# Sample-key staging buffer and ordering of the first FFN weight splits against the sample attention output

A Trainium2 kernel in Tile, reviewed for correctness before it was run.

## The reference

~~~python
import jax, jax.numpy as jnp
from jax import lax
import numpy as np
D_MODEL = 1024
BATCH = 1
SEQ = 512
DEPTH = 2
DEC_BATCH = 1
DEC_SEQ = 32
PAST_LEN = 512
CHUNK = 64
N_EVEN = (DEPTH + 1) // 2
N_ODD = DEPTH // 2
MIX_WIDTH = D_MODEL
SB_WIDTH = MIX_WIDTH // 2
SB_HEAD_DIM = 64
N_SB_HEADS = SB_WIDTH // SB_HEAD_DIM
SB_SCALE = SB_HEAD_DIM ** -0.5
Q_BLOCK = 128
D_RNN = MIX_WIDTH // 2
N_LRU_BLOCKS = 8
LRU_BLOCK = D_RNN // N_LRU_BLOCKS
CONV_W = 4
LRU_C = 8.0
IN_WIDTH = 3 * SB_WIDTH + 2 * D_RNN
POOL_WINDOWS = (2, 4, 8, 16)
N_POOL_GROUPS = len(POOL_WINDOWS)
POOL_GROUP = D_MODEL // N_POOL_GROUPS
POOL_BUF = max(POOL_WINDOWS) - 1
D_FF = -(-8 * D_MODEL // (3 * 256)) * 256
EPS = 1e-6
kernel_name = "stickbreak_rglru_pool_streaming_step"
def rmsnorm(x, g):
    xf = x.astype(jnp.float32)
    y = xf * lax.rsqrt(jnp.mean(xf * xf, axis=-1, keepdims=True) + EPS)
    return (y * g.astype(jnp.float32)).astype(x.dtype)
def swiglu(x, w_gate, w_up, w_down):
    return (jax.nn.silu(x @ w_gate) * (x @ w_up)) @ w_down
def sb_block(q, k, v, q_pos, k_pos):
    z = jnp.einsum('bqhd,bkhd->bhqk', q, k).astype(jnp.float32) * SB_SCALE
    before = (k_pos[None, :] < q_pos[:, None])[None, None]
    log_not = jnp.where(before, jax.nn.log_sigmoid(-z), 0.0)
    between = lax.cumsum(log_not, axis=3, reverse=True) - log_not
    w = jnp.where(before, jnp.exp(jax.nn.log_sigmoid(z) + between), 0.0)
    return jnp.einsum('bhqk,bkhd->bqhd', w.astype(v.dtype), v)
def sb_prompt(q, k, v):
    b, s = q.shape[0], q.shape[1]
    nb = s // Q_BLOCK
    qb = q.reshape(b, nb, Q_BLOCK, N_SB_HEADS, SB_HEAD_DIM).swapaxes(0, 1)
    pos_b = jnp.arange(s).reshape(nb, Q_BLOCK)
    k_pos = jnp.arange(s)
    out = lax.map(lambda a: sb_block(a[0], k, v, a[1], k_pos), (qb, pos_b))
    return out.swapaxes(0, 1).reshape(b, s, N_SB_HEADS, SB_HEAD_DIM)
def causal_conv(u, buf, w, b):
    t = u.shape[1]
    up = jnp.concatenate([buf.astype(u.dtype), u], axis=1)
    y = b + sum(up[:, i:i + t] * w[i] for i in range(CONV_W))
    return y, up[:, -(CONV_W - 1):]
def rg_lru(u, h0, rg_w, rg_b, ig_w, ig_b, lam):
    b, t, _ = u.shape
    ub = u.reshape(b, t, N_LRU_BLOCKS, LRU_BLOCK)
    r = jax.nn.sigmoid(jnp.einsum('btnc,ncd->btnd', ub, rg_w).reshape(b, t, D_RNN) + rg_b)
    i = jax.nn.sigmoid(jnp.einsum('btnc,ncd->btnd', ub, ig_w).reshape(b, t, D_RNN) + ig_b)
    log_a = (-LRU_C * r * jax.nn.softplus(-lam)).astype(jnp.float32)
    a = jnp.exp(log_a)
    x_in = jnp.sqrt(-jnp.expm1(2.0 * log_a)) * (i * u).astype(jnp.float32)
    def combine(left, right):
        a1, b1 = left
        a2, b2 = right
        return a1 * a2, a2 * b1 + b2
    a_cum, h_zero = lax.associative_scan(combine, (a, x_in), axis=1)
    h = h_zero + a_cum * h0[:, None].astype(jnp.float32)
    return h.astype(u.dtype), h[:, -1].astype(u.dtype)
def hybrid_mixer(xn, past_k, past_v, h0, conv_buf, w_in, conv_w, conv_b, rg_w, rg_b, ig_w, ig_b, lam, w_out):
    b, t, _ = xn.shape
    proj = xn @ w_in
    q, k, v, u, g = jnp.split(proj, [SB_WIDTH, 2 * SB_WIDTH, 3 * SB_WIDTH, 3 * SB_WIDTH + D_RNN], axis=-1)
    q = q.reshape(b, t, N_SB_HEADS, SB_HEAD_DIM)
    k = k.reshape(b, t, N_SB_HEADS, SB_HEAD_DIM)
    v = v.reshape(b, t, N_SB_HEADS, SB_HEAD_DIM)
    if past_k is None:
        attn = sb_prompt(q, k, v)
    else:
        p = past_k.shape[1]
        k_all = jnp.concatenate([past_k.astype(k.dtype), k], axis=1)
        v_all = jnp.concatenate([past_v.astype(v.dtype), v], axis=1)
        attn = sb_block(q, k_all, v_all, p + jnp.arange(t), jnp.arange(p + t))
    uc, conv_new = causal_conv(u, conv_buf, conv_w, conv_b)
    h, h_last = rg_lru(uc, h0, rg_w, rg_b, ig_w, ig_b, lam)
    lru_out = h * jax.nn.gelu(g)
    y = jnp.concatenate([attn.reshape(b, t, SB_WIDTH), lru_out], axis=-1) @ w_out
    return y.astype(xn.dtype), k, v, h_last, conv_new
def pool_mixer(xn, buf, start_pos, pool_w, pool_scale):
    b, t, _ = xn.shape
    xcat = jnp.concatenate([buf.astype(xn.dtype), xn], axis=1)
    xf = xcat.astype(jnp.float32)
    cs = jnp.concatenate([jnp.zeros((b, 1, D_MODEL), jnp.float32), jnp.cumsum(xf, axis=1)], axis=1)
    pos = start_pos + jnp.arange(t)
    outs = []
    for gi, win in enumerate(POOL_WINDOWS):
        sl = slice(gi * POOL_GROUP, (gi + 1) * POOL_GROUP)
        end = cs[:, POOL_BUF + 1:POOL_BUF + 1 + t, sl]
        begin = cs[:, POOL_BUF + 1 - win:POOL_BUF + 1 - win + t, sl]
        cnt = jnp.minimum(win, pos + 1).astype(jnp.float32)[None, :, None]
        outs.append((end - begin) / cnt - xf[:, POOL_BUF:, sl])
    d = jnp.stack(outs, axis=2)
    y = jnp.einsum('btgc,gcd->btgd', d, pool_w.astype(jnp.float32)).reshape(b, t, D_MODEL)
    y = y * pool_scale.astype(jnp.float32)
    return y.astype(xn.dtype), xcat[:, -POOL_BUF:]
def trunk(x, past_k, past_v, h0, conv0, pool0, start_pos,
          hyb_w_in, hyb_conv_w, hyb_conv_b, hyb_rg_w, hyb_rg_b, hyb_ig_w, hyb_ig_b, hyb_lambda, hyb_w_out,
          pool_w, pool_scale, norm_mix, norm_ffn, ffn_gate, ffn_up, ffn_down, norm_final):
    ks, vs, hs, cs, ps = [], [], [], [], []
    for layer in range(DEPTH):
        j = layer // 2
        xn = rmsnorm(x, norm_mix[layer])
        if layer % 2 == 0:
            pk = None if past_k is None else past_k[j]
            pv = None if past_v is None else past_v[j]
            y, k_new, v_new, h_new, c_new = hybrid_mixer(
                xn, pk, pv, h0[j], conv0[j], hyb_w_in[j], hyb_conv_w[j], hyb_conv_b[j],
                hyb_rg_w[j], hyb_rg_b[j], hyb_ig_w[j], hyb_ig_b[j], hyb_lambda[j], hyb_w_out[j])
            ks.append(k_new)
            vs.append(v_new)
            hs.append(h_new)
            cs.append(c_new)
        else:
            y, p_new = pool_mixer(xn, pool0[j], start_pos, pool_w[j], pool_scale[j])
            ps.append(p_new)
        x = x + y
        x = x + swiglu(rmsnorm(x, norm_ffn[layer]), ffn_gate[layer], ffn_up[layer], ffn_down[layer]).astype(x.dtype)
    return (rmsnorm(x, norm_final), jnp.stack(ks), jnp.stack(vs), jnp.stack(hs), jnp.stack(cs), jnp.stack(ps))
def setup_inputs(seed: int = 0) -> dict:
    key = jax.random.key(seed)
    ks = jax.random.split(key, 32)
    def nrm(k, shape, scale=1.0):
        return jax.random.normal(k, shape, jnp.float32) * scale
    a0 = jax.random.uniform(ks[14], (N_EVEN, D_RNN), jnp.float32, minval=0.9, maxval=0.999) ** (1.0 / LRU_C)
    return {
        "x_prompt": nrm(ks[0], (BATCH, SEQ, D_MODEL)),
        "x_sample": nrm(ks[1], (DEC_BATCH, DEC_SEQ, D_MODEL)),
        "cache_sb_k": nrm(ks[2], (N_EVEN, DEC_BATCH, PAST_LEN, N_SB_HEADS, SB_HEAD_DIM)),
        "cache_sb_v": nrm(ks[3], (N_EVEN, DEC_BATCH, PAST_LEN, N_SB_HEADS, SB_HEAD_DIM)),
        "state_lru_h": nrm(ks[4], (N_EVEN, DEC_BATCH, D_RNN), 0.5),
        "state_lru_conv": nrm(ks[5], (N_EVEN, DEC_BATCH, CONV_W - 1, D_RNN)),
        "state_pool": nrm(ks[6], (N_ODD, DEC_BATCH, POOL_BUF, D_MODEL)),
        "hyb_w_in": nrm(ks[7], (N_EVEN, D_MODEL, IN_WIDTH), D_MODEL ** -0.5),
        "hyb_conv_w": nrm(ks[8], (N_EVEN, CONV_W, D_RNN), CONV_W ** -0.5),
        "hyb_conv_b": nrm(ks[9], (N_EVEN, D_RNN), 0.01),
        "hyb_rg_w": nrm(ks[10], (N_EVEN, N_LRU_BLOCKS, LRU_BLOCK, LRU_BLOCK), LRU_BLOCK ** -0.5),
        "hyb_rg_b": nrm(ks[11], (N_EVEN, D_RNN), 0.01),
        "hyb_ig_w": nrm(ks[12], (N_EVEN, N_LRU_BLOCKS, LRU_BLOCK, LRU_BLOCK), LRU_BLOCK ** -0.5),
        "hyb_ig_b": nrm(ks[13], (N_EVEN, D_RNN), 0.01),
        "hyb_lambda": jnp.log(a0) - jnp.log1p(-a0),
        "hyb_w_out": nrm(ks[15], (N_EVEN, MIX_WIDTH, D_MODEL), MIX_WIDTH ** -0.5),
        "pool_w": nrm(ks[16], (N_ODD, N_POOL_GROUPS, POOL_GROUP, POOL_GROUP), POOL_GROUP ** -0.5),
        "pool_scale": 1.0 + nrm(ks[17], (N_ODD, D_MODEL), 0.1),
        "norm_mix": 1.0 + nrm(ks[18], (DEPTH, D_MODEL), 0.1),
        "norm_ffn": 1.0 + nrm(ks[19], (DEPTH, D_MODEL), 0.1),
        "ffn_gate": nrm(ks[20], (DEPTH, D_MODEL, D_FF), D_MODEL ** -0.5),
        "ffn_up": nrm(ks[21], (DEPTH, D_MODEL, D_FF), D_MODEL ** -0.5),
        "ffn_down": nrm(ks[22], (DEPTH, D_FF, D_MODEL), D_FF ** -0.5),
        "norm_final": 1.0 + nrm(ks[23], (D_MODEL,), 0.1),
    }
def reference(x_prompt, x_sample, cache_sb_k, cache_sb_v, state_lru_h, state_lru_conv, state_pool,
              hyb_w_in, hyb_conv_w, hyb_conv_b, hyb_rg_w, hyb_rg_b, hyb_ig_w, hyb_ig_b, hyb_lambda, hyb_w_out,
              pool_w, pool_scale, norm_mix, norm_ffn, ffn_gate, ffn_up, ffn_down, norm_final):
    b = x_prompt.shape[0]
    dt = x_prompt.dtype
    h0_p = jnp.zeros((N_EVEN, b, D_RNN), dt)
    conv0_p = jnp.zeros((N_EVEN, b, CONV_W - 1, D_RNN), dt)
    pool0_p = jnp.zeros((N_ODD, b, POOL_BUF, D_MODEL), dt)
    y_prompt, k_p, v_p, h_p, conv_p, pool_p = trunk(
        x_prompt, None, None, h0_p, conv0_p, pool0_p, 0,
        hyb_w_in, hyb_conv_w, hyb_conv_b, hyb_rg_w, hyb_rg_b, hyb_ig_w, hyb_ig_b, hyb_lambda, hyb_w_out,
        pool_w, pool_scale, norm_mix, norm_ffn, ffn_gate, ffn_up, ffn_down, norm_final)
    y_sample, k_s, v_s, h_s, conv_s, pool_s = trunk(
        x_sample, cache_sb_k, cache_sb_v, state_lru_h, state_lru_conv, state_pool, cache_sb_k.shape[2],
        hyb_w_in, hyb_conv_w, hyb_conv_b, hyb_rg_w, hyb_rg_b, hyb_ig_w, hyb_ig_b, hyb_lambda, hyb_w_out,
        pool_w, pool_scale, norm_mix, norm_ffn, ffn_gate, ffn_up, ffn_down, norm_final)
    return (y_prompt, y_sample, k_p, v_p, h_p, conv_p, pool_p, k_s, v_s, h_s, conv_s, pool_s)
_drawn_inputs = setup_inputs
def setup_inputs(seed=0):
    import zlib
    import numpy as np
    out = dict(_drawn_inputs(seed))
    spreads = {}
    factors = {'hyb_rg_b': 8.0, 'hyb_ig_b': 8.0}
    for name, (base, spread) in spreads.items():
        noise = np.random.default_rng([zlib.crc32(name.encode()), seed]).standard_normal(out[name].shape)
        drawn = base * np.exp(spread * noise) if base else spread * noise
        out[name] = __import__('jax').numpy.asarray(drawn.astype(out[name].dtype))
    for name, factor in factors.items():
        out[name] = (out[name] * factor).astype(out[name].dtype)
    return out
~~~

## The kernel before

This version passed the check below.

Parts that the change does not touch are left out, as marked.

~~~python
import math
from contextlib import ExitStack
import concourse.bass as bass
import concourse.tile as tile
from concourse import mybir
from concourse.masks import make_identity
from concourse._compat import with_exitstack
F32 = mybir.dt.float32
F32R = mybir.dt.float32r
AF = mybir.ActivationFunctionType
ALU = mybir.AluOpType
P = 128
NS, NP = 32, 512
T = NS + NP
HN = T // 2
HALVES = ((0, slice(0, HN)), (1, slice(HN, T)))
LAST = (slice(0, NS + 256), slice(NS + 256, T))
D = 1024
KD = D // P
NH, DH = 8, 64
DR = 512
DFF = 2816
EPS = 1e-6
LT = 547
WINDOWS = (2, 4, 8, 16)
@with_exitstack
def kernel_body(
# ... lines 28 to 31 left out
    pool_w, pool_scale, norm_mix, norm_ffn, ffn_gate, ffn_up, ffn_down, norm_final,
    y_p, y_s, k_p, v_p, h_p, c_p, pl_p, k_s, v_s, h_s, c_s, pl_s,
):
    nc = tc.nc
    ve, ac, gp, pe = nc.vector, nc.scalar, nc.gpsimd, nc.tensor
    cst = ctx.enter_context(tc.tile_pool(name="cst", bufs=1))
    big = ctx.enter_context(tc.tile_pool(name="big", bufs=1))
    s2 = ctx.enter_context(tc.tile_pool(name="s2", bufs=2))
    psm = ctx.enter_context(tc.tile_pool(name="psm", bufs=2, space=bass.MemoryType.PSUM))
    pguard = tc.tile_pool(name="pacc", bufs=2, space=bass.MemoryType.PSUM, reuse_waits="tile")
    pacc = pguard.__enter__()
    def opened(name, side, bufs=1):
        guard = tc.tile_pool(name=name, bufs=bufs, side=side, reuse_waits="tile")
        return guard, guard.__enter__()
    lg, lp = opened("lp", "left")
    sl = ctx.enter_context(tc.tile_pool(name="sl", bufs=1, side="right"))
# ... lines 48 to 53 left out
    def accp():
        return pacc.tile([P, 2, 512], F32, tag="acc", name=nm("acc"))
    def small(t="sm"):
        return psm.tile([P, 512], F32, tag=t, name=nm(t))
    turn = {"sA": 0, "sB": 0}
    def scr(t):
        i = turn[t] % 3 + 3 * (t == "sB")
        turn[t] += 1
        return sl.tile([P, 1024], F32, tag=f"w{i}", name=nm(t))
    rr = lambda ap: ap.bitcast(F32R)
    def half(ap):
        return ap.rearrange("p (a b) -> p a b", a=2)
    nosync = mybir.DependencyInfo(mybir.DependencyClass.NoSync, mybir.DependencyReason.DATA)
    phases = [[], []]
    def phase(table):
        ins = ac.preload_act_table_set(table).ins
        for p in phases[1]:
            tc.add_manual_dep(ins, p.name, nosync, reason="table")
        phases[0], phases[1] = [ins], []
    def act(*a, **k):
        i = ac.activation(*a, **k).ins
        for p in phases[0]:
            tc.add_manual_dep(i, p.name, nosync, reason="table")
# ... lines 77 to 79 left out
    for t in range(4):
        xt = scr(("sA", "sA", "sA", "sB", "sB")[t])
        nc.sync.dma_start(xt, x_prompt[0, P * t : P * (t + 1), :])
        xin.append(xt)
    xsin = scr("sB")
    nc.sync.dma_start(xsin[:NS], x_sample[0])
    gvec = cst.tile([KD, P], F32, name="gvec")
    ac.dma_start(gvec, norm_mix[0].rearrange("(k p) -> k p", p=P))
    ident = cst.tile([P, P], F32, name="ident")
    make_identity(nc, ident)
    ones = cst.tile([P, P], F32, name="ones")
    gp.memset(ones, 1.0)
    eps = cst.tile([P, 1], F32, name="eps")
    gp.memset(eps, EPS)
    vec = cst.tile([96, P], F32, name="vec")
# ... lines 95 to 109 left out
    m01 = cst.tile([P, NS], F32, name="m01")
# ... lines 111 to 114 left out
    mone = cst.tile([P, NS], F32, name="mone")
    gp.tensor_scalar(mone, m01, -1.0, 1.0, op0=ALU.mult, op1=ALU.add)
    cols0 = cst.tile([P, KD], F32, name="cols0")
# ... lines 118 to 120 left out
    cols = cst.tile([P, 96], F32, name="cols")
    col = lambda i: cols[:, i : i + 1] if i >= KD else cols0[:, i : i + 1]
    def load_w(src, nk):
        raw = wp.tile([P, 8, P], F32, tag="raw", name=nm("raw"))
        nc.sync.dma_start(raw[:, :nk], src.rearrange("(k p) m -> p k m", p=P))
        hi = wp.tile([P, 8, P], F32R, tag="whi", name=nm("whi"))
        ac.activation(hi[:, :nk], raw[:, :nk], AF.Copy)
        lo = wp.tile([P, 8, P], F32R, tag="wlo", name=nm("wlo"))
        ve.tensor_tensor(lo[:, :nk], raw[:, :nk], hi[:, :nk].bitcast(F32), op=ALU.subtract)
        return hi, lo
    def mm3(ps, w, wi, xh, xl, first, last, parts):
        wh, wl = w
        seq = [(wh, xh), (wh, xl), (wl, xh)]
        for j, (a, b) in enumerate(seq):
            for h, s in parts:
                pe.matmul(ps[:, h, : s.stop - s.start], lhsT=a[:, wi, :], rhs=b[:, s],
                          start=first and j == 0, stop=last and j == 2)
    def gemm_steps(ps, src, xh, xl, order=None, parts=HALVES):
        n = src.shape[0] // P
        step = 8 if n == 8 else n // 2
# ... lines 141 to 145 left out
        return [lambda a=(pos, j, i): one(*a)
                for pos in range(0, n, step) for j, i in enumerate(order or range(step))]
    def gemm(*a, **k):
        for f in gemm_steps(*a, **k):
            f()
    x = big.tile([P, KD, T], F32, name="x")
    def finish_rs(ss, parts):
        rt = s2.tile([P, 8], F32, tag="rt", name=nm("rt"), bufs=1)
# ... lines 154 to 165 left out
    class Norm:
        def __init__(self, gcol):
            self.gcol = gcol
            self.xh, self.xl = [], []
            self.acc = s2.tile([P, T + NS], F32, tag="nacc", name=nm("nacc"), bufs=1)[:, :T]
        def square(self, k):
            if k == 0:
                ac.activation(self.acc, x[:, k], AF.Square)
            else:
                t = s2.tile([P, T + NS], F32, tag="nsq", name=nm("nsq"), bufs=1)[:, :T]
                ac.activation(t, x[:, k], AF.Square)
                ve.tensor_add(self.acc, self.acc, t)
        def tiles(self, k):
            return [lp.tile([P, T], F32R, tag=f"x{p}{k}", name=nm("x" + p)) for p in "hl"]
        def split(self, k, f=None):
            g = col(self.gcol + k)
            h, l = self.tiles(k)
            (f or ac.activation)(h, x[:, k], AF.Copy, scale=g)
            ve.scalar_tensor_tensor(l, x[:, k], g, h.bitcast(F32), op0=ALU.mult, op1=ALU.subtract)
            self.xh.append(h)
            self.xl.append(l)
# ... lines 187 to 189 left out
        def rs_tok(self, parts):
# ... lines 191 to 193 left out
            for r0, c, a in parts:
                o = (slice(r0, r0 + a.shape[1]), c, c + 1)
                pe.matmul(pr[o[0], c : c + 1], lhsT=a, rhs=ones[:, 0:1], start=True, stop=True)
                sl.append(o)
            return finish_rs(pr, [(slice(0, P), 0, 4)] + sl[4:])
        def rs(self):
            r = self.r = s2.tile([P, T], F32, tag="rs", name=nm("rs"), bufs=1)
# ... lines 201 to 207 left out
    class Forms(Norm):
# ... lines 209 to 212 left out
        def tmp(self, i):
            b = hp.tile([P, T], F32, tag=f"h{'hl'[i % 2]}{self.t0 + i // 2}", name=nm("tmp"))
# ... lines 215 to 225 left out
        def put(self, n, j, src, scale=None):
            h, l = [t[:, j] for t in self.form(n)]
            if scale is None:
                ac.activation(h, src, AF.Copy)
                ve.tensor_tensor(l, src, h.bitcast(F32), op=ALU.subtract)
            else:
                ac.activation(h, src, AF.Copy, scale=scale)
                ve.scalar_tensor_tensor(l, src, scale, h.bitcast(F32), op0=ALU.mult, op1=ALU.subtract)
        def add(self, k):
            j, g = k % 4, col(self.gcol + k)
            x0, x1 = x[:, k, :HN], x[:, k, HN:]
            if k < 4:
# ... lines 238 to 240 left out
                self.put("b11", j, x0, g)
                ve.tensor_tensor(d, x0, x1, op=ALU.subtract)
                self.put("n1", j, d, g)
            else:
# ... lines 245 to 249 left out
                self.put("b21", j, x0, g)
                ve.scalar_tensor_tensor(r, x[:, j, HN:], g0, t, op0=ALU.mult, op1=ALU.subtract)
                self.put("t3", j, r, -1.0)
                ve.scalar_tensor_tensor(q, x0, g, q, op0=ALU.mult, op1=ALU.subtract)
                self.put("t4", j, q, -1.0)
                self.put("b22", j, t)
            self.square(k)
    class LateForms(Forms):
# ... lines 258 to 264 left out
        def tmp2(self, i):
            return [hp.tile([P, T], F32R if i > 3 else F32, tag=f"h{p}{i}", name=nm("tmp")) for p in "hl"]
        def add(self, k, at):
# ... lines 268 to 271 left out
            sq = self.acc if k == 0 else hp.tile([P, T], F32, tag=f"h{'hl'[k % 2]}0", name=nm("nsq"))
            ac.activation(sq, x[:, k], AF.Square)
            def low():
                for src, h, l in bs:
                    ve.scalar_tensor_tensor(l, src, gk, h.bitcast(F32), op0=ALU.mult, op1=ALU.subtract)
                if k:
                    ve.tensor_add(self.acc, self.acc, sq)
# ... lines 279 to 283 left out
            if k < 4:
                h, l = [b[:, j] for b in self.form("n1")]
                at(1, lambda: ve.tensor_tensor(d, x[:, k, :HN], x[:, k, HN:], op=ALU.subtract))
                at(2, lambda: ac.activation(h, d, AF.Copy, scale=gk))
                at(3, lambda: ve.scalar_tensor_tensor(l, d, gk, h.bitcast(F32), op0=ALU.mult, op1=ALU.subtract))
            else:
                at(1, lambda: ac.activation(t, x[:, k, HN:], AF.Copy, scale=gk))
        def sum(self, n, i, at):
# ... lines 292 to 295 left out
            def value():
                for j in range(2):
# ... lines 298 to 300 left out
                    elif n == "t3":
                        ve.scalar_tensor_tensor(d[:, j], x[:, k, HN:], g(k), t[:, j], op0=ALU.mult, op1=ALU.subtract)
                    else:
                        ve.scalar_tensor_tensor(q[:, j], x[:, 4 + k, :HN], g(4 + k), q[:, j], op0=ALU.mult, op1=ALU.subtract)
            at(0, value)
            at(1, lambda: ac.activation(h, o, AF.Copy, scale=-1.0))
            at(2, lambda: ve.scalar_tensor_tensor(l, o, -1.0, h.bitcast(F32), op0=ALU.mult, op1=ALU.subtract))
    warm = accp()
    for i in range(6):
        pe.matmul(warm[:, 0, :P], lhsT=ones, rhs=ones, start=True, stop=True)
    n0 = Norm(0)
    for t in range(4):
# ... lines 313 to 327 left out
    ss = cst.tile([P, 8], F32, name="ss")
# ... lines 329 to 333 left out
    rs = s2.tile([P, T], F32, tag="rs", name="rs0", bufs=1)
    spread(rs, rt, [slice(NS + P * t, NS + P * (t + 1)) for t in range(4)] + [slice(0, NS)])
    rsv = half(rs)
    kcs = [lp.tile([P, 512], F32, tag=f"kc{i}", name=nm("kc")) for i in range(2)]
# ... lines 338 to 343 left out
    sp = cst.tile([P, 4], F32, name="sp")
    lq_ = cst.tile([P, 4], F32, name="lq_")
    ly = cst.tile([P, 4], F32, name="ly")
    ly2 = cst.tile([P, 4], F32, name="ly2")
# ... lines 348 to 362 left out
    spm4 = cst.tile([P, 4], F32, name="spm4")
    ve.tensor_scalar(spm4, sp, -4.0, None, op0=ALU.mult)
    sp2 = cst.tile([P, 4], F32, name="sp2")
    ve.tensor_scalar(sp2, sp, 2.0, None, op0=ALU.mult)
    gb = cst.tile([P, 8], F32, name="gb")
    ve.tensor_scalar(gb, cols[:, 68:76], 0.5, None, op0=ALU.mult)
    stt = cst.tile([P, 4, 8], F32, name="stt")
    H, lru = [], []
    for c in range(4):
        ps = accp()
        gemm(ps, W0[:, 1536 + P * c : 1536 + P * (c + 1)], n0.xh, n0.xl)
        U = scr("sA")
# ... lines 375 to 379 left out
        Y = scr("sB")
# ... lines 381 to 386 left out
        tr = hp.tile([P, 548], F32, tag=f"hh{4 + c}", name=nm("tr"))
        ti = hp.tile([P, 548], F32, tag=f"hl{c}", name=nm("ti"))
        for bd, dst, gi in ((bdr, tr, 0), (bdi, ti, 4)):
            for s, e in ((0, 274), (274, LT)):
                pg = small("z" if s else "sm")
                pe.matmul(pg[:, : e - s], lhsT=bd[:, c, :], rhs=Y[:, s:e], start=True, stop=True)
                act(dst[:, s:e], pg[:, : e - s], AF.Tanh, bias=gb[:, gi + c : gi + c + 1], scale=0.5)
        ve.scalar_tensor_tensor(ti[:, :LT], ti[:, :LT], 1.0, Y[:, :LT], op0=ALU.add, op1=ALU.mult)
        a = hp.tile([P, 548], F32, tag=f"hh{c}", name=nm("a"))
# ... lines 396 to 403 left out
    def behind(i):
        tc.add_manual_dep(i.ins, mark[-1].ins.name, nosync, reason="order")
# ... lines 406 to 409 left out
    def lru_scan(c):
        a, tr, ti = lru[c]
        h = hp.tile([P, T], F32, tag=f"hl{4 + c}", name=nm("H"))
# ... lines 413 to 418 left out
    def states_out():
# ... lines 420 to 422 left out
        sto = s2.tile([P, 512], F32, tag="wt", name="sto")
# ... lines 424 to 429 left out
    for t in range(4):
        nc.sync.dma_start(kraw[t // 2][:, 512 * (t % 2) : 512 * (t % 2 + 1)],
                          cache_k[0, 0, P * t : P * (t + 1)].rearrange("t h d -> t (h d)"))
    vc = [lp.tile([P, 512], F32, tag=f"vc{t}", name=nm("vc")) for t in range(4)]
    for t in range(4):
        nc.sync.dma_start(vc[t], cache_v[0, 0, P * t : P * (t + 1)].rearrange("t h d -> t (h d)"))
    kcT = []
    def cached_k(p):
        pk = small()
        for t in range(4):
            o = 512 * (t % 2) + P * p
            pe.transpose(pk[:, P * t : P * (t + 1)], kraw[t // 2][:, o : o + P], ident)
        kc = lp.tile([P, 512], F32, tag=f"kc{p}", name=nm("kc"))
        ac.activation(kc, pk, AF.Copy)
        kcT.append(kc)
    mh, ml = [], []
    def mixed(p):
        mh.append(hp.tile([P, T], F32R, tag=f"hh{p}", name=nm("mh")))
        ml.append(hp.tile([P, T], F32R, tag=f"hl{p}", name=nm("ml")))
    vtm = lp.tile([P, 2048], F32, tag="vtm", name="vtm").rearrange("p (t c) -> p t c", t=4)
    vsm = lp.tile([NS, 512], F32, tag="vsm", name="vsm")
# ... lines 451 to 456 left out
    def unit_z(p, i):
        N = P * (i + 1)
        wt, ft = scr("sA"), scr("sB")
        for r in range(2):
# ... lines 461 to 466 left out
            else:
                pe.matmul(zp[:, :N], lhsT=qT[p][s, NS : NS + P], rhs=kT[p][s, NS : NS + N], start=True, stop=True)
            w, f = wt[:, r * N : (r + 1) * N], ft[:, r * N : (r + 1) * N]
            act(f, zp[:, :N], AF.Sigmoid, scale=-1.0)
# ... lines 471 to 476 left out
    def unit_t(p, i, r):
        N = P * (i + 1)
# ... lines 479 to 481 left out
        wt = s2.tile([P, 512], F32, tag="wt", name=nm("wt"))
        ac.activation(wt[:, :N], pw[:, :N], AF.Copy)
        wts[p, i, r] = wt
    def unit_o(p, i):
        po = small()
        for r in range(2):
            for j in range(i + 1):
                pe.matmul(po[64 * r : 64 * r + 64, :P], lhsT=vtm[:, j, P * p + 64 * r : P * p + 64 * r + 64],
                          rhs=wts[p, i, r][:, P * j : P * (j + 1)], start=j == 0, stop=j == i)
        d = slice(NS + P * i, NS + P * (i + 1))
        ac.activation(mh[p][:, d], po[:, :P], AF.Copy)
        ve.tensor_tensor(ml[p][:, d], po[:, :P], mh[p][:, d].bitcast(F32), op=ALU.subtract)
    wts = {}
    def k_tok(p):
        pk = small()
        for t in range(4):
            pe.transpose(pk[:, P * t : P * (t + 1)], kT[p][:, NS + P * t : NS + P * (t + 1)], ident)
        ko = big.tile([P, 512], F32, tag="ko", name=nm("ko"))
        ac.activation(ko, pk, AF.Copy)
        nc.sync.dma_start(k_p[0, 0].rearrange("(t p) h d -> p t (h d)", p=P)[:, :, P * p : P * (p + 1)],
                          ko.rearrange("p (t c) -> p t c", t=4))
    def k_smp(p):
        pk = small()
        pe.transpose(pk[:NS, :P], kT[p][:, 0:NS], ident)
        ks = big.tile([P, 512], F32, tag="ko", name=nm("ks"))
        ac.activation(ks[:NS, :P], pk[:NS, :P], AF.Copy)
        nc.sync.dma_start(k_s[0, 0].rearrange("t h d -> t (h d)")[:, P * p : P * (p + 1)], ks[:NS, :P])
    def v_tok(p):
        pk = small()
        for t in range(4):
            pe.transpose(pk[:, P * t : P * (t + 1)], vT[p][:, NS + P * t : NS + P * (t + 1)], ident)
        ac.activation(vtm[:, :, P * p : P * (p + 1)], pk.rearrange("p (t c) -> p t c", t=4), AF.Copy)
    def v_smp(p):
        pk = small()
        pe.transpose(pk[:NS, :P], vT[p][:, 0:NS], ident)
        ac.activation(vsm[:, P * p : P * (p + 1)], pk[:NS, :P], AF.Copy)
    vT = []
    parts = {}
    def split_in(name, p, t):
        i = (4 if name == "q" else 6) if p else (10 if name == "q" else 11)
        h = hp.tile([P, 512], F32R, tag=f"hh{i}", name=nm(name + "h"))
        l = hp.tile([P, 512], F32R, tag=f"hh{i + 1}" if p else f"hl{i}", name=nm(name + "l"))
        ac.activation(h, t[:, NS:T], AF.Copy)
        mark.append(ve.tensor_tensor(l, t[:, NS:T], h.bitcast(F32), op=ALU.subtract))
        parts[name, p] = h, l
    def qkv(p):
        pq, pk, pv = accp, accp, accp
        def q_out(ps):
            q = hp.tile([P, T], F32, tag=f"hh{8 + p}", name=nm("q"))
            ve.scalar_tensor_tensor(half(q[:, :T]), ps[:, :, :HN], DH ** -0.5, rsv, op0=ALU.mult, op1=ALU.mult)
            qT.append(q)
            split_in("q", p, q)
        def k_out(ps):
            k = hp.tile([P, T], F32, tag=f"hl{8 + p}", name=nm("k"))
            ve.tensor_mul(half(k[:, :T]), ps[:, :, :HN], rsv)
            kT.append(k)
            split_in("k", p, k)
        def v_out(ps):
            v = s2.tile([P, T], F32, tag=("nacc", "nsq")[p % 2], name=nm("v"), bufs=1)
            mark.append(ve.tensor_mul(half(v[:, :T]), ps[:, :, :HN], rsv))
            vT.append(v)
        return [f for j, out in enumerate((q_out, k_out, v_out))
                for f in steps(W0[:, 512 * j + P * p : 512 * j + P * (p + 1)], n0.xh, n0.xl, out)]
    def steps(src, xh, xl, out, **k):
        ps = []
        def first(f):
            ps.append(accp())
            fs.extend(gemm_steps(ps[0], src, xh, xl, **k))
        fs = []
        def go(j):
            if j == 0:
                first(None)
            fs[j]()
            if j == KD - 1:
                out(ps[0])
        return [lambda j=j: go(j) for j in range(KD)]
    def v_out():
        nc.sync.dma_start(v_p[0, 0].rearrange("(t p) h d -> p t (h d)", p=P), vtm)
        nc.sync.dma_start(v_s[0, 0].rearrange("t h d -> t (h d)"), vsm)
    at = big.tile([P, P], F32, tag="at", name="at")
    def sample_z(r):
        s = slice(64 * r, 64 * r + 64)
        zp, zq = small("z"), small("z")
        for p in range(4):
            o = slice(32 * p, 32 * p + 32)
            lq = qT[p][s, 0:NS]
            pe.matmul(zp[o, :512], lhsT=lq, rhs=kcT[p][s], start=True, stop=True)
            pe.matmul(zq[o, :NS], lhsT=lq, rhs=kT[p][s, 0:NS], start=True, stop=True)
        z, f = [scr(t)[:, :T] for t in ("sA", "sB")]
        for t, sg in ((f, -1.0), (z, 1.0)):
            act(t[:, 0:512], zp, AF.Sigmoid, scale=sg)
            act(t[:, 512:T], zq[:, :NS], AF.Sigmoid, scale=sg)
        ve.tensor_tensor(f[:, 512:T], f[:, 512:T], mone, op=ALU.max)
        ve.tensor_mul(z[:, 512:T], z[:, 512:T], m01)
        stick(z, f)
        wts["s", r] = z
    def sample_t(r, new):
        z = wts["s", r]
        pw = small()
        wt = s2.tile([P, 512], F32, tag="wt", name=nm("wt"))
        if new:
            pe.transpose(pw[:NS, :P], z[:, 512:T], ident)
            ac.activation(wt[:NS, :P], pw[:NS, :P], AF.Copy)
        else:
            for j in range(4):
                pe.transpose(pw[:, P * j : P * (j + 1)], z[:, P * j : P * (j + 1)], ident)
            ac.activation(wt, pw, AF.Copy)
        wts["s", r, new] = wt
    def sample_o(r):
        wt, wn = wts["s", r, 0], wts["s", r, 1]
        po = small()
        pov = po[:, :256]
        hv = lambda ap: ap.rearrange("t (p two d) -> t two p d", two=2, d=64)[:, r]
        for j in range(4):
            pe.matmul(pov, lhsT=wt[:, P * j : P * (j + 1)], rhs=hv(vc[j]), start=j == 0, stop=False)
        pe.matmul(pov, lhsT=wn[:NS, :P], rhs=hv(vsm), start=False, stop=True)
        for p in range(4):
            o = slice(32 * p, 32 * p + 32)
            ve.tensor_copy(at[o, 64 * r : 64 * r + 64], po[o, 64 * p : 64 * p + 64])
    def sample_out():
        pt = small()
        pe.transpose(pt[:, :P], at, ident)
        for p in range(4):
            ac.activation(mh[p][:, 0:NS], pt[:, NS * p : NS * (p + 1)], AF.Copy)
        for p in range(4):
            ve.tensor_tensor(ml[p][:, 0:NS], pt[:, NS * p : NS * (p + 1)], mh[p][:, 0:NS].bitcast(F32), op=ALU.subtract)
    def gate(c):
        def out(ps):
            g = hp.tile([P, T], F32, tag=f"hh{4 + c}", name=nm("G"))
            ve.tensor_mul(half(g), ps[:, :, :HN], rsv)
            t = s2.tile([P, T], F32, tag=("nacc", "nsq")[c % 2], name=nm("gt"), bufs=1)
            ac.activation(t, g, AF.Square, scale=0.044715 ** 0.5)
            ve.scalar_tensor_tensor(t, t, 1.0, g, op0=ALU.add, op1=ALU.mult)
            act(t, t, AF.Tanh, scale=(2.0 / math.pi) ** 0.5)
            ve.scalar_tensor_tensor(t, t, 1.0, g, op0=ALU.add, op1=ALU.mult)
            ve.scalar_tensor_tensor(t, t, 0.5, H[c], op0=ALU.mult, op1=ALU.mult)
            h = hp.tile([P, T], F32R, tag=f"hh{4 + c}", name=nm("mh"))
            l = hp.tile([P, T], F32R, tag=f"hl{4 + c}", name=nm("ml"))
            ac.activation(h, t, AF.Copy)
            ve.tensor_tensor(l, t, h.bitcast(F32), op=ALU.subtract)
            mh.append(h)
            ml.append(l)
        return steps(W0[:, 2048 + P * c : 2048 + P * (c + 1)], n0.xh, n0.xl, out)
    def add_x(ps, m):
        ve.tensor_add(half(x[:, m]), half(x[:, m]), ps[:, :, :HN])
    n1 = []
    def mix_out(m):
        def out(ps):
            add_x(ps, m)
            if m > 1:
                n1[0].add(m)
        return steps(w_out[0][:, P * m : P * (m + 1)], mh, ml, out, order=(4, 5, 6, 0, 1, 2, 7, 3))
    main = [f for p in range(4) for f in qkv(p)] + [f for c in range(4) for f in gate(c)]
    main += [f for pair in zip(mix_out(0), mix_out(1)) for f in pair]
# ... lines 636 to 660 left out
    lp2 = ctx.enter_context(tc.tile_pool(name="lp2", bufs=1, side="left", reuse_waits="tile"))
    def fb(i, n):
        return lp2.tile([P, 2176 if i == 12 else 1088], F32, tag=f"fb{i}", name=nm(n))
    spare, held = list(range(6)), {}
    def slot(n, dt=F32):
        i = spare.pop(0)
        t = (sl if i < 6 else sl2).tile([P, 1024], dt, tag=f"w{i}", name=nm(n))
# ... lines 668 to 673 left out
    PAIRS = DFF // P // 2
# ... lines 675 to 691 left out
    class Supply:
        def __init__(self, l, plain=False):
            self.l, self.raw, self.w, self.start = l, {}, {}, None
            self.ops = []
            for fp in range(PAIRS):
# ... lines 697 to 701 left out
        def due(self, fp):
            k = (fp - 1) // 2
            fs = [f for f in (4 * k - 2, 4 * k - 1, 4 * k + 1, 4 * k) if f >= 0]
            return fs if fp else [], (0, 1) if fp == PAIRS else (1 - fp % 2,)
        def rows(self, fp, at):
            fs, hs = self.due(fp)
            for (t0, t1), (f, h) in zip(at, [(f, h) for h in hs for f in fs[::2]]):
                r = ffn_down[self.l][P * (f // 2 * 2) : P * (f // 2 * 2 + 2), 512 * h : 512 * (h + 1)]
                r = r.rearrange("(i p) c -> p i c", p=P)
                self.load(t0, (f // 2, h), lambda t, r=r: nc.sync.dma_start(t.rearrange("p (i c) -> p i c", i=2), r))
                self.split(t1, (f // 2, h), (f // 2, h))
        def row(self, f, h):
            return [t.rearrange("p (i c) -> p i c", i=2)[:, f % 2] for t in self.need((f // 2, h))]
        def op(self, at, cost, f):
            self.ops.append((self.base + at, cost, f))
        def load(self, at, n, f):
            def go():
                self.raw[n] = slot(f"r{n[0]}")
                f(self.raw[n])
            self.op(at, 1, go)
        def split(self, at, n, *drop):
            def go():
                hi, lo, raw = slot(f"h{n[0]}", F32R), slot(f"l{n[0]}", F32R), self.raw[n]
                ac.activation(hi, raw, AF.Copy)
                ve.tensor_tensor(lo, raw, hi.bitcast(F32), op=ALU.subtract)
                self.w[n] = hi, lo
                give(*[self.raw.pop(d) for d in drop])
            self.op(at, 2, go)
        def blocks(self, at, n, *which):
            def go(t):
                for b, (f, kh) in enumerate(which):
                    for u, src in enumerate((ffn_gate, ffn_up)):
                        w = src[self.l][512 * kh : 512 * (kh + 1), P * f : P * (f + 1)].rearrange("(k p) m -> p k m", p=P)
                        if b:
                            gp.dma_start(v(t)[:, u], w, accum_op=ALU.add)
                        else:
                            nc.sync.dma_start(v(t)[:, u], w)
            self.load(at, n, go)
        def add(self, at, n, a, b, *drop):
            def go():
                t = self.raw[n] = slot(f"r{n[0]}")
                ve.tensor_add(t, self.raw[a], self.raw[b])
                give(*[self.raw.pop(d) for d in drop])
            self.op(at, 1, go)
        def pair(self, fp):
            n = lambda s: (s, fp)
            f0, f1 = 2 * fp, 2 * fp + 1
            self.blocks(-19, n("t1"), (f1, 0), (f1, 1))
# ... lines 750 to 756 left out
            self.blocks(0, n("a12"), (f0, 1))
            self.blocks(2, n("a22"), (f1, 1))
            self.split(4, n("t3"), n("t3"))
            self.split(6, n("a12"))
            self.add(7, n("t4"), n("t2"), n("a12"), n("t2"), n("a12"))
            self.split(8, n("a22"), n("a22"))
            self.split(10, n("t4"), n("t4"))
        def plain(self, fp):
            for j, (t0, t1) in enumerate(((-20, -12), (-18, -10), (-9, -5), (-8, -4))):
                n = f"a{j // 2 + 1}{j % 2 + 1}", fp
                self.blocks(t0, n, (2 * fp + j // 2, j % 2))
                self.split(t1, n, n)
        def ahead(self):
            if self.start is None:
                self.start = beat.now
            while self.ops and self.ops[0][0] <= beat.now - self.start and len(spare) >= self.ops[0][1]:
                self.ops.pop(0)[2]()
        def need(self, n):
            while n not in self.w:
                self.ops.pop(0)[2]()
            return self.w[n]
        def done(self, n):
            give(*self.w.pop(n))
    supply = Supply(0)
    supply.need(("t1", 0))
    n1.append(Forms(16, 8))
    n1[0].add(0)
    n1[0].add(1)
    for m in range(2, KD):
        for f in mix_out(m):
            f()
    for guard in (wg, hg, pguard):
        guard.__exit__(None, None, None)
    hp = ctx.enter_context(tc.tile_pool(name="hp2", bufs=1, side="right", reuse_waits="tile"))
    sc = ctx.enter_context(tc.tile_pool(name="sc2", bufs=2, side="right", reuse_waits="tile"))
    sl2 = ctx.enter_context(tc.tile_pool(name="sl2", bufs=1, side="right", reuse_waits="tile"))
    spare += range(6, 17)
    pone = ctx.enter_context(tc.tile_pool(name="pone", bufs=4, space=bass.MemoryType.PSUM, reuse_waits="tile"))
    def one(n):
        return pone.tile([P, 512], F32, tag="one", name=nm(n))
    ORDER = (("a11", "b11"), ("t1", "n1"), ("t2", "n2"), ("t3", "t3"), ("a12", "b21"), ("a22", "t4"), ("t4", "b22"))
    def hidden(n, t, f, hid):
        a, b = [hp.tile([P, T], F32R, tag=f"h{p}{f % 6}", name=nm("h" + p)) for p in "hl"]
        def low():
            ve.tensor_tensor(b, t, a.bitcast(F32), op=ALU.subtract)
            hid[f] = a, b
        beat.later(n, lambda: ac.activation(a, t, AF.Copy))
        beat.later(n + 1, low)
    def plain(sup, nin, hid):
        s, out = [sc.tile([P, 2 * T], F32, tag=t, bufs=1, name=nm(t)).rearrange("p (f c) -> p f c", f=2) for t in "su"]
        acc = {}
        def mm(i, us, k, bank=None):
            for u in us:
                n = f"a{i + 1}{k // 4 + 1}", 0
                wh, wl = [v(w)[:, u, k % 4] for w in sup.need(n)]
                for h in range(2):
# ... lines 813 to 815 left out
                    for j, (a, b) in enumerate(((wh, bh), (wh, bl), (wl, bh))):
                        pe.matmul(acc[i, u, h], lhsT=a, rhs=b, start=k == 0 and j == 0, stop=k == KD - 1 and j == 2,
                                  skip_group_check=True)
            if k % 4 == 3 and us[-1]:
                sup.done(n)
# ... lines 821 to 830 left out
    def strassen(sup, nin, fp, hid):
        st = {}
        def product(i, u):
            if i == 0 and u == 0:
                st["s"], st["u"] = [sc.tile([P, 2 * T], F32, tag=t, bufs=1, name=nm(t)).rearrange("p (f c) -> p f c", f=2) for t in "su"]
            if i == 0:
                st["abc", u] = [sc.tile([P, HN], F32, tag=t, name=nm(t)) for t in "abc"]
# ... lines 838 to 847 left out
            for n, (lt, r) in enumerate(mms):
                pe.matmul(o, lhsT=lt, rhs=r, start=first and n == 0, stop=n == 11, skip_group_check=True)
            if u:
                sup.done((a, fp))
# ... lines 852 to 862 left out
            elif i == 3:
                ac.activation(pc, o, AF.Copy)
                Z = st["Z", u]
                beat.later(1, lambda: ve.scalar_tensor_tensor(out[:, 1, h1], Z, -1.0, pc, op0=ALU.mult, op1=ALU.subtract))
            elif i == 4:
                ve.tensor_tensor(out[:, 0, h0], o, pa, op=ALU.add)
# ... lines 869 to 886 left out
        return [lambda i=i, u=u: product(i, u) for i in range(7) for u in range(2)]
    def ffn(sup, nin, after=None, mid={}, last=None, first=None):
        hid = {} if first is None else first
        def down(fp):
# ... lines 891 to 908 left out
        def last_down():
            fs, _ = sup.due(PAIRS)
            groups = [(0, 1)] + [(m,) for m in range(2, KD)]
            for ms in groups:
                ps = {(m, h): one("ps")[:, :HN] for m in ms for h in range(2)}
                for i, f in enumerate(fs):
                    for (m, h), o in ps.items():
                        (wh, wl), (a, b) = sup.row(f, m // 4), hid[f]
                        c, s = slice(P * (m % 4), P * (m % 4 + 1)), HALVES[h][1]
                        for j, (lt, r) in enumerate(((wh, a), (wh, b), (wl, a))):
                            pe.matmul(o, lhsT=lt[:, c], rhs=r[:, s], start=i == 0 and j == 0,
                                      stop=i == len(fs) - 1 and j == 2, skip_group_check=True)
                    if i % 2 or len(ms) > 1:
                        beat.tick(sup)
# ... lines 923 to 931 left out
        for fp in range(PAIRS):
            if fp or first is None:
                prods, sums = strassen(sup, nin, fp, hid), down(fp)
                for n, f in enumerate(prods):
# ... lines 936 to 939 left out
                    for _ in range(n > 3 if few else 0 if n < 5 else 3 if n == 5 else 1):
                        if sums:
                            sums.pop(0)()
        if last:
            last()
        beat.flush()
        if after:
            last_down()
        return hid
    BW = HN - NS - P
    NL = 512 - P - 3 * BW
    TS = [(NS, P)] + [(NS + P - 15 + BW * t, P) for t in range(3)] + [(T - NL - 15, NL + 15), (0, NS)]
    bm = hp.tile([P, 4 * BW], F32, name="bm").rearrange("p (g c) -> p g c", g=4)
    bf = hp.tile([P, 512], F32, name="bf").rearrange("p (g c) -> p g c", g=4)
    bl = big.tile([P, 512], F32, tag="ko", name="bl")[:, : 4 * (NL + NS)].rearrange("p (g c) -> p g c", g=4)
# ... lines 955 to 958 left out
    eye = big.tile([P, P], F32, name="eye")[:, :BW]
    eyl = cst.tile([P, NL], F32, name="eyl")[: NL + 15]
# ... lines 961 to 988 left out
    def pool_load():
# ... lines 990 to 993 left out
        pool["hraw"] = s2.tile([P, 512], F32, tag="wt", name="hraw")
        gp.dma_start(pool["hraw"][:120, :P], st_pool[0, 0].rearrange("t (k p) -> (t k) p", p=P))
    hist = big.tile([P, P], F32, tag="at", name="hist")[:, :120].rearrange("p (k t) -> p k t", k=KD)
# ... lines 997 to 1014 left out
    def after0(m, *_):
# ... lines 1016 to 1020 left out
        if m >= 4:
# ... lines 1022 to 1025 left out
            pwl.append(rr(pool["lb"][g // 2][:, 512 * (g % 2) : 512 * (g % 2 + 1)]))
            ve.tensor_tensor(pwl[g], pw[g], h.bitcast(F32), op=ALU.subtract)
    def scales(n):
        n.out = n.rs()
        phase("silu_and_others")
    ET = mybir.EngineType
# ... lines 1032 to 1039 left out
    na30 = cst.tile([P, 30], F32, name="na30")
    pst = cst.tile([P, KD, 30], F32, name="pst")
# ... lines 1042 to 1047 left out
    def pool_in(pi, t, i):
        c, n = TS[t]
        for k in range(4 * i, 4 * i + 4):
            o = pi[:n, 256 * (k // 2 % 2) : 256 * (k // 2 % 2 + 1)]
            hi, lo = pwh[:, 256 * k : 256 * (k + 1)], pwl[k // 2][:, 256 * (k % 2) : 256 * (k % 2 + 1)]
            for j, (l, r) in enumerate(((n2.xh[k], hi), (n2.xl[k], hi), (n2.xh[k], lo))):
                pe.matmul(o, lhsT=l[:, c : c + n], rhs=r, start=k % 2 == 0 and j == 0, stop=k % 2 == 1 and j == 2)
    def pool_mid(pi, t, i, eng):
# ... lines 1056 to 1061 left out
    def pool_state(hf):
# ... lines 1063 to 1065 left out
        so = s2.tile([P, 512], F32, tag="wt", name=nm("so"))
# ... lines 1067 to 1078 left out
    def pool_out(m):
# ... lines 1080 to 1090 left out
        ):
            pe.matmul(o, lhsT=l, rhs=r, start=True, stop=True)
        for h, pp in enumerate((pa, pb)):
            xs = x[:, m, h * HN : (h + 1) * HN]
# ... lines 1095 to 1097 left out
    with tc.manual_schedule(engines=queues):
        supply = Supply(1, plain=True)
        for _ in range(2):
            supply.ops.pop(0)[2]()
# ... lines 1102 to 1159 left out
    TT = [(slice(0, NS), y_s[0])] + [(slice(NS + P * t, NS + P * (t + 1)), y_p[0][P * t : P * (t + 1)]) for t in range(4)]
    def final(sup, hid):
# ... lines 1162 to 1164 left out
        fss = cst.tile([P, 16], F32, name="fss")
        fin = {}
        def begin(t):
# ... lines 1168 to 1173 left out
            for m in range(KD):
                pe.matmul(fin[t][m // 4][:n, P * (m % 4) : P * (m % 4 + 1)], lhsT=x[:, m, s], rhs=ident, is_transpose=True,
                          start=m % 4 == 0, stop=False, skip_group_check=True)
        def add(t, fs, stop):
            s, _ = TT[t]
            n = s.stop - s.start
            for h in range(2):
                for i, f in enumerate(fs):
                    (wh, wl), (a, b) = sup.row(f, h), hid[f]
                    for j, (lt, r) in enumerate(((a, wh), (b, wh), (a, wl))):
                        pe.matmul(fin[t][h][:n], lhsT=lt[:, s], rhs=r, start=False,
                                  stop=stop and i == len(fs) - 1 and j == 2, skip_group_check=True)
        def out(t):
            s, dst = TT[t]
# ... lines 1188 to 1195 left out
            for h in range(2):
                c = slice(512 * h, 512 * (h + 1))
                ve.scalar_tensor_tensor(y[:n, c], fin[t][h][:n], q[:, 2:3], grow[:n, c], op0=ALU.mult, op1=ALU.mult)
                (ac if h else nc.sync).dma_start(dst[:, c], y[:n, c])
            give(y)
        phase("sqrt_and_others")
        for t in range(3):
            begin(t)
            add(t, fs[:-1], False)
        for t in range(3):
            add(t, fs[-1:], True)
            out(t)
        for t in range(3, 5):
            begin(t)
            add(t, fs, True)
            out(t)
    with tc.manual_schedule(engines=queues):
        final(supply, ffn(supply, n3, first=first))
_INS = [
# ... lines 1215 to 1218 left out
_OUTS = [
# ... lines 1220 to 1225 left out
def kernel(**inputs):
# ... lines 1227 to 1230 left out
    from concourse.bass_utils import run_bass_kernel_spmd as _run
    nc = _bacc.Bacc("TRN2", target_bir_lowering=False, num_devices=1)
    arrays, args = {}, []
    for name in _INS:
        a = _np.ascontiguousarray(inputs[name])
        arrays[f"in_{name}_dram"] = a
        args.append(nc.dram_tensor(f"in_{name}_dram", a.shape, _mybir.dt.from_np(a.dtype), kind="ExternalInput").ap())
    for i, (shape, dtype) in enumerate(_OUTS):
        dt = _mybir.dt.from_np(_np.dtype(dtype))
        args.append(nc.dram_tensor(f"out_{i}_dram", shape, dt, kind="ExternalOutput").ap())
    with _tile.TileContext(nc, schedule_with_timeline_sim=True) as tc:
        kernel_body(tc, *args)
    r = _run(nc, [arrays], core_ids=[0])
    return tuple(r.results[0][f"out_{i}_dram"] for i in range(len(_OUTS)))
~~~

## The change

The sample rows of K get a small staging tile of their own, so their copy and store no longer take turns with the larger prompt-K staging tile. The first weight splits for the FFN, traced just before the remaining output-projection columns, are placed behind the last sample-attention copies on ScalarE and VectorE. This keeps the scheduler from running the splits ahead of work that the output projection waits for. No arithmetic changes.

~~~diff
--- before.py
+++ after.py
@@ -502,11 +502,11 @@
                           ko.rearrange("p (t c) -> p t c", t=4))
     def k_smp(p):
         pk = small()
         pe.transpose(pk[:NS, :P], kT[p][:, 0:NS], ident)
-        ks = big.tile([P, 512], F32, tag="ko", name=nm("ks"))
-        ac.activation(ks[:NS, :P], pk[:NS, :P], AF.Copy)
-        nc.sync.dma_start(k_s[0, 0].rearrange("t h d -> t (h d)")[:, P * p : P * (p + 1)], ks[:NS, :P])
+        ks = big.tile([P, P], F32, tag="ks", name=nm("ks"))
+        ac.activation(ks[:NS], pk[:NS, :P], AF.Copy)
+        nc.sync.dma_start(k_s[0, 0].rearrange("t h d -> t (h d)")[:, P * p : P * (p + 1)], ks[:NS])
     def v_tok(p):
         pk = small()
         for t in range(4):
             pe.transpose(pk[:, P * t : P * (t + 1)], vT[p][:, NS + P * t : NS + P * (t + 1)], ident)
@@ -557,8 +557,9 @@
         return [lambda j=j: go(j) for j in range(KD)]
     def v_out():
         nc.sync.dma_start(v_p[0, 0].rearrange("(t p) h d -> p t (h d)", p=P), vtm)
         nc.sync.dma_start(v_s[0, 0].rearrange("t h d -> t (h d)"), vsm)
+    last = {}
     at = big.tile([P, P], F32, tag="at", name="at")
     def sample_z(r):
         s = slice(64 * r, 64 * r + 64)
         zp, zq = small("z"), small("z")
@@ -601,11 +602,11 @@
     def sample_out():
         pt = small()
         pe.transpose(pt[:, :P], at, ident)
         for p in range(4):
-            ac.activation(mh[p][:, 0:NS], pt[:, NS * p : NS * (p + 1)], AF.Copy)
+            last["ac"] = ac.activation(mh[p][:, 0:NS], pt[:, NS * p : NS * (p + 1)], AF.Copy)
         for p in range(4):
-            ve.tensor_tensor(ml[p][:, 0:NS], pt[:, NS * p : NS * (p + 1)], mh[p][:, 0:NS].bitcast(F32), op=ALU.subtract)
+            last["ve"] = ve.tensor_tensor(ml[p][:, 0:NS], pt[:, NS * p : NS * (p + 1)], mh[p][:, 0:NS].bitcast(F32), op=ALU.subtract)
     def gate(c):
         def out(ps):
             g = hp.tile([P, T], F32, tag=f"hh{4 + c}", name=nm("G"))
             ve.tensor_mul(half(g), ps[:, :, :HN], rsv)
@@ -721,10 +722,13 @@
             self.op(at, 1, go)
         def split(self, at, n, *drop):
             def go():
                 hi, lo, raw = slot(f"h{n[0]}", F32R), slot(f"l{n[0]}", F32R), self.raw[n]
-                ac.activation(hi, raw, AF.Copy)
-                ve.tensor_tensor(lo, raw, hi.bitcast(F32), op=ALU.subtract)
+                i = ac.activation(hi, raw, AF.Copy)
+                j = ve.tensor_tensor(lo, raw, hi.bitcast(F32), op=ALU.subtract)
+                if early:
+                    tc.add_manual_dep(i.ins, last["ac"].ins.name, nosync, reason="order")
+                    tc.add_manual_dep(j.ins, last["ve"].ins.name, nosync, reason="order")
                 self.w[n] = hi, lo
                 give(*[self.raw.pop(d) for d in drop])
             self.op(at, 2, go)
         def blocks(self, at, n, *which):
@@ -776,10 +780,12 @@
                 self.ops.pop(0)[2]()
             return self.w[n]
         def done(self, n):
             give(*self.w.pop(n))
+    early = True
     supply = Supply(0)
     supply.need(("t1", 0))
+    early = False
     n1.append(Forms(16, 8))
     n1[0].add(0)
     n1[0].add(1)
     for m in range(2, KD):
~~~

## The check

The check is the build for the chip, then a run in the instruction-level simulator with its race detector on. The run must end, and the outputs must be finite and agree with the reference within bounds. The ways it can end:

A. it passes
B. a data race: two accesses to the same memory (SBUF, PSUM or DRAM) that nothing orders, a PSUM bank conflict among them
C. a semaphore race: a wait that different increments can meet, or an increment or clear that is not ordered with a wait and can change what the wait sees
D. deadlock or hang: instructions wait on each other for ever, whether the build finds the cycle, the simulator stops, or the run times out
E. NaN or inf turns up in an output or on the way
F. wrong values: finite, but they differ from the reference by more than the check allows
G. a read of memory that was never written or still holds another tile's data, or an access out of bounds
H. the build refuses the kernel: no space, an operand or instruction that the hardware rules do not allow, or a check of the builder such as low-precision accumulation
I. the chip stops the program with an error

## The review, before the run

**Space (highest risk).** `ks = big.tile([P, P], F32, tag="ks", ...)` is a new tag in `big`, a pool that lives for the whole kernel, so every phase loses 512 B per partition. The Trainium skill's "SBUF — State Buffer" page gives about 208 KiB usable.

The FFN phase looks fullest. Bytes per partition:
- `lp2`: 12 × 4352 + 8704 = 60,928.
- `sl` and `sl2`: 17 slots × 4096 = 69,632.
- `hp2`: twelve `h` tags at 2176, plus `bm` 1792 and `bf` 2048, about 29,952.
- `sc2`: `s` and `u` 8704, plus `a`, `b`, `c` at two buffers 6528, in all 15,232.
- `big` before the change: `x` 17,408, `ko` 2048, `at` and `eye` 512 each, in all 20,480.
- `s2`: about 10,900.

These sum to about 207,100 B, leaving roughly 5,700 B for `cst`. The visible `cst` tiles come to about 4,480 B. Some 1,200 B is then left for whatever the omitted lines allocate. 512 B fits what is visible, but the margin is thin and cannot be closed from this text.

**The `ks` tile.** Each `k_smp(p)` writes `ks[:NS]` on ScalarE and stores the same [32, 128] region. With one buffer, the next trip's write waits for the previous store, which Tile tracks. The DMA reads only rows 0 to 31, exactly those written. The destination slice `[:, P * p : P * (p + 1)]` is also [32, 128]. Safe.

**The `ko` tag.** It keeps the `k_tok` tiles and later `bl`. Removing users from a tag cannot create a cycle when the remaining users keep their tag and order. Each `k_tok` tile is written and then stored before the next one is traced.

**Is `last` filled in time?** `sample_out` writes `mh[p][:, 0:NS]`. `main` contains `mix_out(0)` and `mix_out(1)`, which read all of `mh`, so `sample_out` must be traced inside that section. `supply.need(("t1", 0))` comes afterwards, so `last["ac"]` and `last["ve"]` exist. `mm3` and `ffn` have parameters called `last`, which only shadow it locally.

**Scope of `early`.** It is a local of `kernel_body`, read by the nested `go`. It is set before the first `need` and cleared right after. No `split` closure runs earlier, because `Supply(0)` only queues operations. Later splits, including those of `Supply(1, plain=True)`, see False, so no edge reaches the later manually scheduled regions.

**Direction and kind of the edges.** `tc.add_manual_dep(i.ins, last["ac"].ins.name, nosync, ...)` has the form of `behind`: the later instruction first, the earlier one's name second. Both ends are on ScalarE, and the other pair is on VectorE, so a NoSync edge needs no semaphore. The `.ins` attribute on both kinds of result is already used by `act` and `mark`.

**Deadlock.** Both new edges run from a later-traced instruction to an earlier one, so trace order still satisfies every dependency. The split tiles use `w0` to `w5`, shared with the `scr` tiles of attention. Those `scr` tiles are traced earlier and finish without any split. `sample_out` needs `at`, the sample weights and an `sm` bank, none of which waits on a split. Delaying the splits therefore blocks nothing they wait for. `slot` pops the same indices as before.

**Races and PSUM.** No data edge is removed. The manual edges are additional to Tile's tracking, so the raw-to-`hi`-to-`lo` chain keeps its synchronisation. `pt` in `sample_out` keeps its bank and readers. The splits use `AF.Copy`, which the Trainium skill's "ScalarE: Activation LUTs" page lists among the functions present in every set, so their position against `phase` does not matter.

**Numerics and uninitialised reads.** Values, dtypes and accumulation order are unchanged. `hi` is written in full before `lo` reads it.

The place that deserves the least trust is the extra 512 B in `big`. Every other suspicion is closed by trace order or an existing idiom.

A 76%, B 2%, C 1%, D 4%, E 0.5%, F 1%, G 1%, H 14%, I 0.5%.

Forecast: A.

## The result

The version passed the check. It also gave the right result on a Trainium2 chip.

## Which parts matter

Each of these was run through the same check:

- the change without its part at lines 506 to 508 (from `ks = big.tile([P, 512], F32, tag="ko", name=nm("ks"))`) of the kernel before: passed the check

## Why

The change touches two independent places: a staging tile and a scheduling order. The full version passed and was right on the chip. The version without the `ks` part, with the new edges kept, also passed.

**Order edges, direction.** Each edge goes from a split, traced later, to a `sample_out` copy, traced earlier: `tc.add_manual_dep(i.ins, last["ac"].ins.name, nosync, reason="order")`. The argument order matches `act`, where the new activation comes first and the earlier table load's name second. Edges that follow trace order add no backward dependency, so trace order remains a valid order. An edge pointing the other way could hold an attention copy behind work that waits for a slot. That slip was not run.

**Order edges, engines.** `i` and `last["ac"]` are both on ScalarE, and `j` and `last["ve"]` are both on VectorE. A NoSync edge only fixes the issue order, and no data passes along it. The real dependencies (raw to `hi`, `hi` to `lo`, `mh` to `ml`) go through tile accesses that Tile still tracks. Using such an edge to protect a data hand-over would be the dangerous variant, and nothing here does so.

**Slots.** The first splits take their slots from `w0` to `w5`, the tags that `scr` rotates through during attention. The `scr` users come first in code order, and their readers do not need a split. Holding the splits back until after `sample_out` therefore delays nothing that `sample_out` needs.

**Is `last` filled?** `sample_out` must be traced before the output-projection steps that read `mh[0]` to `mh[3]`, because it writes `mh[p][:, 0:NS]` for those four. The order `(4, 5, 6, 0, 1, 2, 7, 3)` starts with steps that do not read them. `supply.need(("t1", 0))` follows the section that holds `mix_out(0)` and `mix_out(1)`. The nested function writes `last["ac"] = ...`, which changes the outer dictionary. A bare `last = ...` would have made a local name and left the dictionary empty. Tracing `sample_out` after `need` would have given a missing key. Neither was run.

**Scope of `early`.** It is true only around `Supply(0)` and the first `need`, so `Supply(1, plain=True)` and every later split add no edge. The parameters named `last` in `mm3` and `ffn` only shadow the dictionary inside those functions.

**The `ks` tile.** The copy writes `ks[:NS]`, which is [32, 128], from `pk[:NS, :P]`, and the store reads the same rows. Storing the whole tile would not have matched the 32-row destination, and 96 of its rows are never written. Keeping the old [P, 512] shape with `ks[:NS]` would have made the shapes disagree with `pk[:NS, :P]`. With one buffer, each new copy waits for the previous store through Tile's release of the slot. The `ko` tag loses these users, and its remaining users keep their order.

**Space.** The tile costs 512 B per partition for the whole kernel. The build accepted it, so it fits. How many bytes remain free is not shown.

**What stays open.** The version with `ks` but without the new edges was not run. No time is shown for any version, so the gain from either part is unknown. The passing runs support the dependency argument but do not print the schedule or the edges.

## On a chip

Little is left open here, because the version also gave the right result on a Trainium2 chip, as the result states. The number of chip runs and the speed are not shown. The Trainium skill's "VectorE: DVE Perf Modes" page says that program order on VectorE does not make a read after write safe without a semaphore, so the NoSync edges are sound only because no data depends on them, which rests on the code.

## The review in hindsight

The forecast was right. The deciding step was the deadlock paragraph: "Both new edges run from a later-traced instruction to an earlier one, so trace order still satisfies every dependency." It was paired with the check that the `scr` users of `w0` to `w5` finish without any split. The check that `last` is filled, argued from `mix_out` reading `mh`, closed another way the build could have stopped.

The largest remaining doubt was space, to which the review gave 14% under H. It added up the visible pools, found a thin margin and said that the sum could not be closed. The pass settles that the extra 512 B fits. It does not confirm the margin itself. The run without the `ks` part also passed, so the order edges do not depend on the new tile.

## What to carry to other kernels

When a change adds scheduling-only edges, check that each runs from a later-traced instruction to an earlier one, that both ends are on one engine, and that no data hand-over relies on it. Then check that the earlier instruction needs no slot held by the delayed one. When a small tile leaves a shared tag for its own, check that writes and reads cover the same rows, and add its bytes to the fullest phase of the pool's lifetime.
